# A change to a kernel

A Trainium2 kernel in Tile for eight cores. Each change is traced through the code before it is run; then its result is given, and at the end why.

## The inputs

From the reference program:

~~~python
D_MODEL = 2048
BATCH = 1
SEQ = 256
DEPTH = 1
CHUNK = 64
HEAD_DIM = 64
SWA_HEADS = (D_MODEL // 2) // HEAD_DIM
SWA_KV_HEADS = 2
SWA_GROUP = SWA_HEADS // SWA_KV_HEADS
WINDOW = 128
WINDOW_CHUNKS = WINDOW // CHUNK
BAND = WINDOW_CHUNKS * CHUNK
SB_HEADS = (D_MODEL // 2) // HEAD_DIM
SB_BLOCK = 128
NUM_BUCKETS = 32
MAX_DISTANCE = 128
W_QA = SWA_HEADS * HEAD_DIM
W_KVA = SWA_KV_HEADS * HEAD_DIM
W_SB = SB_HEADS * HEAD_DIM
MIX_WIDTH = W_QA + W_SB
IN_WIDTH = W_QA + 2 * W_KVA + 3 * W_SB
SPLITS = (W_QA, W_QA + W_KVA, W_QA + 2 * W_KVA, W_QA + 2 * W_KVA + W_SB, W_QA + 2 * W_KVA + 2 * W_SB)
D_FF = -(-8 * D_MODEL // (3 * 256)) * 256
N_MOD = 6
EPS = 1e-6
kernel_name = "hybrid_swa_sink_stickbreak_adaln_block"
_drawn_inputs = setup_float32
def setup_float32(seed: int = 0) -> dict:
    key = jax.random.key(0)
    ks = jax.random.split(key, 20)
    f32 = jnp.float32
    nrm = lambda k, shape, s: jax.random.normal(k, shape, f32) * s
    return {
        "x": nrm(ks[0], (BATCH, SEQ, D_MODEL), 1.0),
        "c": nrm(ks[1], (BATCH, D_MODEL), 1.0),
        "w_ada": nrm(ks[2], (DEPTH, D_MODEL, N_MOD * D_MODEL), 0.5 * D_MODEL ** -0.5),
        "b_ada": nrm(ks[3], (DEPTH, N_MOD * D_MODEL), 0.01),
        "g_mix": 1.0 + nrm(ks[4], (DEPTH, D_MODEL), 0.02),
        "w_in": nrm(ks[5], (DEPTH, D_MODEL, IN_WIDTH), D_MODEL ** -0.5),
        "b_in": nrm(ks[6], (DEPTH, IN_WIDTH), 0.02),
        "rel_bias": nrm(ks[7], (NUM_BUCKETS, SWA_HEADS), 0.5),
        "sinks": nrm(ks[8], (DEPTH, SWA_HEADS), 1.0),
        "g_out_a": 1.0 + nrm(ks[9], (DEPTH, W_QA), 0.02),
        "g_out_b": 1.0 + nrm(ks[10], (DEPTH, W_SB), 0.02),
        "w_o": nrm(ks[11], (DEPTH, MIX_WIDTH, D_MODEL), MIX_WIDTH ** -0.5),
        "b_o": nrm(ks[12], (DEPTH, D_MODEL), 0.02),
        "g_ffn": 1.0 + nrm(ks[13], (DEPTH, D_MODEL), 0.02),
        "w_gate": nrm(ks[14], (DEPTH, D_MODEL, D_FF), D_MODEL ** -0.5),
        "w_up": nrm(ks[15], (DEPTH, D_MODEL, D_FF), D_MODEL ** -0.5),
        "w_down": nrm(ks[16], (DEPTH, D_FF, D_MODEL), D_FF ** -0.5),
        "g_final": 1.0 + nrm(ks[17], (D_MODEL,), 0.02),
    }
def setup_float32(seed=0):
    import zlib
    import numpy as np
    out = dict(_drawn_inputs(seed))
    spreads = {}
    factors = {'b_ada': 3.798,
     'g_mix': 8.0,
     'b_in': 3.714,
     'sinks': 8.0,
     'g_out_a': 8.0,
     'g_out_b': 8.0,
     'b_o': 8.0,
     'g_ffn': 8.0,
     'g_final': 2.838}
    for name, (base, spread) in spreads.items():
        noise = np.random.default_rng([zlib.crc32(name.encode()), seed]).standard_normal(out[name].shape)
        drawn = base * np.exp(spread * noise) if base else spread * noise
        out[name] = __import__('jax').numpy.asarray(drawn.astype(out[name].dtype))
    for name, factor in factors.items():
        out[name] = (out[name] * factor).astype(out[name].dtype)
    return out
def setup_inputs():
    return {k: jnp.asarray(v).astype(jnp.bfloat16) for k, v in setup_float32(0).items()}
~~~

## The kernel

This version passes the check below.

~~~python
import math
import numpy as np
import ml_dtypes
import concourse.bass as bass
from concourse import mybir
BF = mybir.dt.bfloat16
F32 = mybir.dt.float32
F16 = mybir.dt.float16
AF = mybir.ActivationFunctionType
OP = mybir.AluOpType
AX = mybir.AxisListType
ALL = ("core_a", "core_b", "hbm")
EPS = 1e-6
def input_shard_spec():
    return {
        "x": (None, None, ALL),
        "g_mix": (None, ALL),
        "w_in": (None, ALL, None),
        "rel_bias": (None, ALL),
        "sinks": (None, ALL),
        "g_out_a": (None, ALL),
        "g_out_b": (None, ALL),
        "w_o": (None, None, ALL),
        "b_o": (None, ALL),
        "g_ffn": (None, ALL),
        "w_gate": (None, None, ALL),
        "w_up": (None, None, ALL),
        "w_down": (None, ALL, None),
        "g_final": (ALL,),
    }
def t5_bucket(rel):
    n = np.abs(rel)
    nf = np.maximum(n, 1).astype(np.float32)
    scale = np.float32(math.log(128 / 8))
    large = 8 + (np.log(nf / np.float32(8)) / scale * np.float32(8)).astype(np.int32)
    large = np.minimum(large, 15)
    return (rel > 0).astype(np.int32) * 16 + np.where(n < 8, n, large)
def bucket_rows():
    rel = np.arange(320) - 191
    er = np.zeros((32, 320))
    bucket = t5_bucket(rel)
    ok = (rel >= -127) & (rel <= 127)
    er[bucket[ok], np.arange(320)[ok]] = 1
    return er.astype(ml_dtypes.bfloat16)
def kernel(tc, ins, outs):
    nc = tc.nc
    G = [list(range(8))]
    groups = nc.inline_tensor(np.eye(2).astype(np.float32), name="groups")
    edram = nc.inline_tensor(bucket_rows(), name="buckets")
    ET = mybir.EngineType
    from contextlib import ExitStack
    with ExitStack() as es:
        es.enter_context(tc.manual_schedule())
        sb = es.enter_context(tc.sbuf_pool(name="sb", bufs=1))
        pp = es.enter_context(tc.psum_pool(name="pp", bufs=8))
        dr = es.enter_context(tc.tile_pool(name="dr", bufs=1, space=bass.MemoryType.DRAM))
        sb4 = es.enter_context(tc.sbuf_pool(name="sb4", bufs=5))
        sbs = es.enter_context(tc.sbuf_pool(name="sbs", bufs=3))
        def T(shape, dt, name):
            return sb.tile(shape, dt, name=name)
        def TB(shape, dt, name):
            return sb4.tile(shape, dt, name=name, tag="big")
        def TS(shape, dt, name, tag):
            return sbs.tile(shape, dt, name=name, tag=tag)
        def bank(dt=F32):
            n = 512 if dt == F32 else 1024
            return pp.tile([128, n], dt, name="ps", tag="ps")
        def mm(out, lhsT, rhs, start, stop):
            nc.tensor.matmul(out, lhsT, rhs, start=start, stop=stop, skip_group_check=True)
        ident_t = T([128, 128], BF, "ident")
        ident = ident_t[:]
        flip = T([128, 128], BF, "flip")
        negtri16 = T([128, 128], F16, "negtri16")
        mneg = T([128, 128], BF, "mneg")
        zsel = T([128, 136], BF, "zsel")
        warm = T([128, 512], BF, "warm")
        onesb = warm[:, 0:128]
        er = T([32, 320], BF, "er")
        x_own = T([128, 2, 256], BF, "x_own")
        ccol = T([128, 16], BF, "ccol")
        ada1 = [TB([128, 4, 2, 256], BF, f"ada1{q}") for q in range(4)]
        sbw = es.enter_context(tc.sbuf_pool(name="sbw", bufs=1))
        w_in = sbw.tile([128, 2, 4352], BF, name="w_in", tag="wA")
        ada2 = sbw.tile([128, 16, 3, 256], BF, name="ada2", tag="wbig")
        adag = T([128, 16, 256], BF, "adag")
        w_o = T([128, 16, 256], BF, "w_o")
        rows1 = T([14, 128], BF, "rows1")
        rows2 = T([9, 128], BF, "rows2")
        vrow = T([1, 192], BF, "vrow")
        relb = T([32, 2], BF, "relb")
        sink = T([128, 2], BF, "sink")
        st1_r = T([128, 8, 2], F32, "st1_r")
        rkv = T([128, 8, 256], F16, "rkv")
        rqa = T([128, 8, 256], F16, "rqa")
        rqs = T([128, 8, 256], F16, "rqs")
        rks = T([128, 8, 256], F16, "rks")
        rvs = T([128, 8, 256], F16, "rvs")
        og = [T([128, 8, 260], BF, f"og{t}") for t in range(2)]
        yg = [T([128, 8, 260], BF, f"yg{t}") for t in range(2)]
        x1r = [T([128, 256], BF, f"x1r{t}") for t in range(2)]
        gr = T([128, 256], BF, "gr")
        gt2a = rkv[:].bitcast(BF)
        rk_part = rkv[:, 0:2, :].rearrange("p r f -> p (r f)")
        rk_all = rkv[:, 2:4, :].rearrange("p r f -> p (r f)")
        gt2r = T([128, 256], BF, "gt2r")
        rD0 = rks[:].bitcast(BF).rearrange("p r f -> p (r f)")
        rD1 = rvs[:].bitcast(BF)
        fin = [rqa[:].bitcast(BF), rqs[:].bitcast(BF)]
        recvs = [r[:] for r in (st1_r, rkv, rqa, rqs, rks, rvs, *og, *yg, *x1r, gr, gt2r)]
        NR = len(recvs)
        cc = es.enter_context(tc.collective(replica_groups=G, shared_outs=recvs, sems=NR + 28))
        sem_iter = iter(cc.sems)
        def bcast(dst, src, **kw):
            sem = next(sem_iter)
            inc = cc.remote_dma_broadcast_einops(dst, src, remote_sem=sem, **kw)
            cc.wait_inc(sem, inc, acquire=[dst])
        def gather(dst, src):
            bcast(dst, src, repeat="R p f -> S p R f")
        def gather_bits(dst, src):
            sem = next(sem_iter)
            I32 = mybir.dt.int32
            inc = cc.remote_dma_broadcast_einops(dst.bitcast(I32), src.bitcast(I32), remote_sem=sem, repeat="R p f -> S p R f")
            cc.wait_inc(sem, inc, acquire=[dst])
        def a2a_tok(dst, src, pat):
            bcast(dst, src, rearrange=pat, sizes={"S": 8})
        winv = ins["w_in"][0].rearrange("(b p) c -> p b c", p=128)
        nc.sync.dma_start(out=w_in[:, 0, 1280:2304], in_=winv[:, 0, 1280:2304])
        spid = nc.sync.partition_id()
        gpid = nc.gpsimd.partition_id()
        nc.scalar.dma_start(out=x_own[:], in_=ins["x"][0].rearrange("(t p) d -> p t d", p=128))
        nc.scalar.dma_start(out=ccol[:], in_=ins["c"][0].rearrange("(p k) -> p k", p=128))
        nc.scalar.dma_start(out=relb[:], in_=ins["rel_bias"][:, :])
        nc.scalar.dma_start(out=er[:], in_=edram[:, :])
        nc.scalar.preload_act_table_set("natural_log_exp_and_others")
        nc.vector.memset(warm[:], 1.0)
        wps = bank()
        def warm_up(n):
            for i in range(n):
                mm(wps[:], warm[:, 0:128], warm[:], True, True)
        warm_up(8)
        qaZ = T([128, 2, 256], F16, "qaZ")
        qsZ = T([128, 2, 256], F16, "qsZ")
        nc.vector.memset(qaZ[:], 0.0)
        nc.vector.memset(qsZ[:], 0.0)
        pn = T([128, 2, 2, 256], F16, "pn")
        nc.vector.memset(pn[:, 1, :, 0:64], 0.0)
        onesf = T([128, 128], F32, "onesf")
        nc.vector.memset(onesf[:], 1.0)
        nhalf = T([128, 2], F32, "nhalf")
        nc.vector.memset(nhalf[:], -0.5)
        for z in (ident_t, flip, negtri16, mneg, zsel):
            nc.vector.memset(z[:], 0.0)
        epsc = T([128, 1], F32, "epsc")
        nc.vector.memset(epsc[:], EPS)
        st1 = T([128, 2], F32, "st1")
        for t in range(2):
            junk = TS([128, 256], F32, f"junkx{t}", "junk")
            nc.vector.scalar_tensor_tensor(out=junk[:], in0=x_own[:, t, :], scalar=1.0, in1=x_own[:, t, :], op0=OP.mult, op1=OP.mult, accum_out=st1[:, t:t + 1])
        cact = T([128, 16], F16, "cact")
        ce = T([128, 16], F32, "ce")
        nc.scalar.activation(out=ce[:], in_=ccol[:], func=AF.Exp, scale=-1.0)
        nc.vector.tensor_scalar(ce[:], ce[:], 1.0, None, OP.add)
        nc.vector.reciprocal(out=ce[:], in_=ce[:])
        nc.vector.tensor_tensor(out=cact[:], in0=ce[:], in1=ccol[:], op=OP.mult)
        cactf = T([128, 16], F32, "cactf")
        nc.vector.tensor_tensor(out=cactf[:], in0=ce[:], in1=ccol[:], op=OP.mult)
        ones16 = T([128, 128], F16, "ones16")
        nc.vector.memset(ones16[:], 1.0)
        hist = []
        depth = [4]
        SYNC = mybir.DependencyInfo(mybir.DependencyClass.Sync, mybir.DependencyReason.DATA)
        def ld(out, in_):
            i = nc.sync.dma_start(out=out, in_=in_)
            if len(hist) >= depth[0]:
                tc.add_manual_dep(i.ins, hist[-depth[0]].ins.name, SYNC, reason="prefetch depth")
            hist.append(i)
        adav = ins["w_ada"][0].rearrange("(p k) (j c) -> p k j c", p=128, j=6)
        for q in range(4):
            for j in range(2):
                ld(ada1[q][:, :, j, :], adav[:, 4 * q:4 * q + 4, j, bass.ds(spid * 256, 256)])
        trow = T([1, 320, 2], BF, "trow")
        for h in range(2):
            ps = bank()
            mm(ps[0:1, 0:320], relb[:, h:h + 1], er[:], True, True)
            nc.vector.tensor_copy(out=trow[:, :, h], in_=ps[0:1, 0:320])
        warm_up(3)
        skew = dr.tile([640], BF, name="skew")
        nc.sync.dma_start(out=skew[:].rearrange("(p f) -> p f", p=1), in_=trow[:].rearrange("p u h -> p (u h)"))
        for lo, hi in ((1280, 2304), (2304, 3328), (1024, 1280), (0, 1024), (3328, 4352)):
            if hi - lo > 256:
                for b in range(2):
                    if lo != 1280 or b:
                        ld(w_in[:, b, lo:hi], winv[:, b, lo:hi])
            else:
                ld(w_in[:, :, lo:hi], winv[:, :, lo:hi])
                bsk = T([128, 192, 2], BF, "bsk")
                nc.sync.dma_start(out=bsk[:].rearrange("p k h -> p (k h)"), in_=bass.AP(skew[:].tensor, skew[:].offset, [[2, 128], [1, 384]]))
        def ld_ada2(j):
            for q in range(4):
                ld(ada2[:, 4 * q:4 * q + 4, j, :], adav[:, 4 * q:4 * q + 4, 2 + j, bass.ds(spid * 256, 256)])
        def r2(ap):
            return ap.rearrange("o (b p) -> (o b) p", p=128)
        gq = nc.gpsimd
        badv = ins["b_ada"][0].rearrange("(j c) -> j c", j=6)
        gq.dma_start(out=rows1[0:2, :], in_=r2(ins["g_mix"][:, :]))
        for b in range(2):
            gq.dma_start(out=rows1[2 + 6 * b:8 + 6 * b, :], in_=badv[:, bass.ds(gpid * 256 + 128 * b, 128)])
        gather(st1_r[:], st1[:])
        def select(tile, step, base, mult, op, fill):
            nc.gpsimd.affine_select(out=tile[:], in_=tile[:], pattern=[[step, 128]], compare_op=op, fill=fill, base=base, channel_multiplier=mult)
        select(ident_t, -1, 0, 1, OP.not_equal, 1.0)
        select(negtri16, 1, 0, -1, OP.is_ge, -1.0)
        select(mneg, 1, -1, -1, OP.is_ge, -30000.0)
        select(flip, 1, -127, 1, OP.not_equal, 1.0)
        kv = gpid // 4
        mine = T([128, 2], F32, "mine")
        gq.dma_start(out=mine[:], in_=groups[bass.ds(kv, 1), :].to_broadcast([128, 2]))
        bq = ins["b_in"][0]
        b3 = bq[1280:4352].rearrange("(j c) -> j c", j=3)
        gq.dma_start(out=rows2[0:3, :], in_=b3[:, bass.ds(gpid * 128, 128)])
        gq.dma_start(out=rows2[3:4, :], in_=ins["b_in"][:, bass.ds(gpid * 128, 128)])
        gq.dma_start(out=rows2[4:5, 0:64], in_=ins["b_in"][:, bass.ds(kv * 64 + 1024, 64)])
        gq.dma_start(out=rows2[4:5, 64:128], in_=ins["b_in"][:, bass.ds(kv * 64 + 1024, 64)])
        gq.dma_start(out=vrow[:, 0:64], in_=ins["b_in"][:, bass.ds(kv * 64 + 1152, 64)])
        gq.dma_start(out=vrow[:, 64:192], in_=ins["b_in"][:, bass.ds(gpid * 128 + 3328, 128)])
        gq.dma_start(out=rows2[5:6, :], in_=ins["g_out_a"][:, :])
        gq.dma_start(out=rows2[6:7, :], in_=ins["g_out_b"][:, :])
        gq.dma_start(out=rows2[7:9, :], in_=r2(ins["g_ffn"][:, :]))
        gq.dma_start(out=sink[:], in_=ins["sinks"][:, :].to_broadcast([128, 2]))
        bo_row = T([1, 256], BF, "bo_row")
        gq.dma_start(out=bo_row[:], in_=ins["b_o"][:, :])
        gsend = T([128, 256], BF, "gsend")
        gt2 = T([128, 256], BF, "gt2")
        grow = T([128, 256], BF, "grow")
        nc.vector.memset(grow[:], 0.0)
        gq.dma_start(out=grow[0:1, :], in_=ins["b_ada"][:, bass.ds(gpid * 256 + 5 * 2048, 256)])
        def late_small():
            gq.dma_start(out=gsend[:], in_=ins["g_final"][:].unsqueeze(0).to_broadcast([128, 256]))
        def cast(src, dt, name):
            t = T([128, 128], dt, name)
            nc.vector.tensor_copy(out=t[:], in_=src)
            return t
        ident16 = cast(ident, F16, "ident16")
        negones16 = T([128, 128], F16, "negones16")
        nc.vector.memset(negones16[:], -1.0)
        identf = cast(ident, F32, "identf")
        fold = T([128, 2, 16], F32, "fold")
        nc.vector.tensor_reduce(out=fold[:, 0, :], in_=ident.rearrange("p (g e) -> p g e", e=8), axis=AX.X, op=OP.add)
        nc.vector.tensor_reduce(out=fold[:, 1, :], in_=ident.rearrange("p (r a) -> p a r", a=16), axis=AX.X, op=OP.add)
        maf = T([128, 128], F32, "maf")
        nc.vector.tensor_copy(out=maf[:].rearrange("p (g e) -> p g e", e=8), in_=fold[:, 0, :].unsqueeze(2).to_broadcast([128, 16, 8]))
        nc.vector.tensor_copy(out=zsel[:, 7:135:8], in_=fold[:, 1, :])
        fold16 = T([128, 16], F16, "fold16")
        nc.vector.tensor_copy(out=fold16[:], in_=fold[:, 1, :])
        def rstd_of(ssq, n, name, w):
            ms = T([128, w], F32, name + "_ms")
            r = T([128, w], F32, name + "_r")
            nc.vector.tensor_scalar(ms[:], ssq, 1.0 / n, EPS, OP.mult, OP.add)
            nc.gpsimd.tensor_tensor(out=r[:], in0=ms[:], in1=nhalf[:, 0:w], op=OP.pow)
            return r
        def rstd_act(ssq, n, name, w):
            r = T([128, w], F32, name + "_r")
            nc.scalar.activation(out=r[:], in_=ssq, func=AF.Ln, scale=1.0 / n, bias=epsc[:, 0:1])
            nc.scalar.activation(out=r[:], in_=r[:], func=AF.Exp, scale=-0.5)
            return r
        def bcast_cols(r, name):
            d = TS([128, 2, 128], BF, name + "_d", "junk")
            nc.vector.tensor_scalar(d[:, 0, :], identf[:], r[:, 0:1], None, OP.mult)
            nc.vector.scalar_tensor_tensor(out=d[:, 1, :], in0=identf[:], scalar=r[:, 0:1], in1=d[:, 0, :], op0=OP.mult, op1=OP.subtract)
            ps = bank()
            for i in range(2):
                mm(ps[:, 0:128], onesb, d[:, i, :], i == 0, i == 1)
            o = T([128, 128], F32, name + "_b")
            nc.scalar.copy(out=o[:], in_=ps[:, 0:128])
            return o
        ssx = T([128, 2], F32, "ssx")
        nc.vector.tensor_reduce(out=ssx[:], in_=st1_r[:].rearrange("p r s -> p s r"), axis=AX.X, op=OP.add)
        rx = rstd_act(ssx[:], 2048, "rx", 2)
        xn = T([128, 2, 256], F16, "xn")
        for t in range(2):
            nc.vector.tensor_scalar(xn[:, t, :], x_own[:, t, :], rx[:, t:t + 1], None, OP.mult)
        mp1 = bank()
        def mod1(q, j):
            for b in range(2):
                for k in range(4 * q, 4 * q + 4):
                    mm(mp1[:, 2 * j + b:2 * j + b + 1], ada1[q][:, k - 4 * q, j, 128 * b:128 * b + 128], cact[:, k:k + 1], q == 0 and j == 0 and b == 0 and k == 0, k == 15)
        for q in range(2):
            for j in range(2):
                mod1(q, j)
                warm_up(1)
        xnp = bank(F16)
        for t in range(2):
            for b in range(2):
                nc.tensor.transpose(xnp[:, b * 256 + t * 128:b * 256 + t * 128 + 128], xn[:, t, b * 128:b * 128 + 128], ident16[:])
        c1p = bank(BF)
        nc.tensor.transpose(c1p[:, 0:14], rows1[:], ident[0:14, 0:14])
        cv1 = T([128, 14], F32, "cv1")
        nc.vector.tensor_copy(out=cv1[:], in_=c1p[:, 0:14])
        for q in range(2, 4):
            for j in range(2):
                mod1(q, j)
                warm_up(1 if q + j < 4 else 4)
        sh1 = T([128, 2], F32, "sh1")
        A1 = T([128, 2], F32, "A1")
        bad = cv1[:, 2:14].rearrange("p (b j) -> p j b", j=6)
        nc.vector.tensor_tensor(out=sh1[:], in0=mp1[:, 0:2], in1=bad[:, 0, :], op=OP.add)
        nc.vector.tensor_tensor(out=A1[:], in0=mp1[:, 2:4], in1=bad[:, 1, :], op=OP.add)
        nc.vector.scalar_tensor_tensor(out=A1[:], in0=A1[:], scalar=1.0, in1=cv1[:, 0:2], op0=OP.add, op1=OP.mult)
        hT = T([128, 2, 256], F16, "hT")
        for b in range(2):
            nc.vector.tensor_scalar(hT[:, b, :], xnp[:, b * 256:b * 256 + 256], A1[:, b:b + 1], sh1[:, b:b + 1], OP.mult, OP.add)
        bm = T([128, 2, 192], BF, "bm")
        for h in range(2):
            nc.gpsimd.tensor_copy(out=bm[:, h, :], in_=bsk[:, :, h])
        nc.gpsimd.memset(bm[0:64, :, 0:64], -1e30)
        nc.gpsimd.memset(bm[64:128, :, 128:192], -1e30)
        ev = [0]
        def evac(out, in_):
            ev[0] += 1
            if ev[0] % 2 == 1:
                return nc.vector.tensor_copy(out=out, in_=in_)
            return nc.scalar.copy(out=out, in_=in_)
        PROJ = {"qa": 0, "qs": 1280, "ks": 2304, "vs": 3328}
        PDST = {"qa": rqa, "qs": rqs, "ks": rks, "vs": rvs}
        stile = {}
        def proj(nm, parts=range(4)):
            base = PROJ[nm]
            if nm not in stile:
                stile[nm] = TB([128, 8, 256], F16, "s" + nm)
            s = stile[nm]
            for i in parts:
                ps = bank()
                for u in range(2):
                    for b in range(2):
                        c0 = base + 128 * (2 * i + u)
                        mm(ps[:, 256 * u:256 * u + 256], w_in[:, b, c0:c0 + 128], hT[:, b, :], u == 0 and b == 0, b == 1)
                last = evac(s[:, 2 * i:2 * i + 2, :].rearrange("p s f -> p (s f)"), ps[:])
            if i == 3:
                bcast(PDST[nm][:], s[:], rearrange="R p S f -> S p R f")
            return last
        def mod_mm(src, ps=None, ks=range(16)):
            first = ps is None
            if first:
                ps = bank()
            for b in range(2):
                for k in ks:
                    mm(ps[:, b:b + 1], src[:, k, 128 * b:128 * b + 128], cact[:, k:k + 1], first and b == 0 and k == 0, k == 15)
            return ps
        def mod_add(ps, j, name):
            o = T([128, 2], F32, name)
            nc.vector.tensor_tensor(out=o[:], in0=ps[:, 0:2], in1=bad[:, j, :], op=OP.add)
            return o
        def mod_col(src, j, name):
            return mod_add(mod_mm(src), j, name)
        def mod_rows(src, j, name, out, acc=None):
            ps = mod_mm(src, acc)
            yield
            col = mod_add(ps, j, name + "_c")
            d = TS([128, 2, 128], out.dtype, name + "_d", "junk")
            for b in range(2):
                nc.gpsimd.tensor_scalar(d[:, b, :], ident, col[:, b:b + 1], None, OP.mult)
            yield
            ps = bank()
            mm(ps[:, 0:256], onesb, d[:].rearrange("p w f -> p (w f)"), True, True)
            nc.scalar.copy(out=out, in_=ps[:, 0:256])
            yield
        def psum_sum(lhsT, r, ps):
            for R in range(8):
                mm(ps[:, 0:256], lhsT, r[:, R, :], R == 0, R == 7)
        def tree(r):
            for n in (4, 2, 1):
                last = nc.vector.tensor_tensor(out=r[:, 0:n, :], in0=r[:, 0:n, :], in1=r[:, n:2 * n, :], op=OP.add)
            return last
        def zero_padded_q(dst, r, col, act):
            ps = bank()
            psum_sum(ident, r, ps)
            if act:
                for h in range(2):
                    p = slice(64 * h, 64 * h + 64)
                    nc.scalar.activation(out=dst[p, h, :], in_=ps[p, 0:256], func=AF.Identity, bias=q8[p, col // 3:col // 3 + 1], scale=0.125)
            else:
                for c in (slice(0, 128), slice(128, 256)):
                    for h in range(2):
                        p = slice(64 * h, 64 * h + 64)
                        nc.vector.tensor_scalar(dst[p, h, c], ps[p, c], cv2[p, col:col + 1], 0.125, OP.add, OP.mult)
        def logits(t):
            nb = t + 1
            z = bank()
            for h in range(2):
                for kb in range(nb):
                    o = (h * nb + kb) * 128
                    mm(z[:, o:o + 128], ksT[:, 128 * kb:128 * kb + 128], qsZ[:, h, 128 * t:128 * t + 128], h == 0 and kb == 0, kb < t)
                    if kb == t:
                        mm(z[:, o:o + 128], ident, mneg[:], False, True)
            az.append(T([128, 256 * nb], F32, f"az{t}"))
            zs.append(z)
        def log_abs(t):
            e, z, n = az[t], zs[t], 256 * (t + 1)
            nc.scalar.activation(out=e[:], in_=z[:, 0:n], func=AF.Abs)
        def log_soft(t):
            e = az[t]
            nc.scalar.activation(out=e[:], in_=e[:], func=AF.Exp, scale=-1.0)
            nc.scalar.activation(out=e[:], in_=e[:], func=AF.Ln, bias=1.0)
        def softplus(t):
            for _ in softplus_parts(t):
                pass
        def softplus_parts(t):
            n = 256 * (t + 1)
            w = T([128, n], F16, f"sp{t}")
            nc.vector.scalar_tensor_tensor(out=w[:], in0=zs[t][:, 0:n], scalar=0.0, in1=az[t][:], op0=OP.max, op1=OP.add)
            yield
            u = T([128, n], F16, f"ls{t}")
            nc.vector.scalar_tensor_tensor(out=u[:], in0=zs[t][:, 0:n], scalar=0.0, in1=az[t][:], op0=OP.min, op1=OP.subtract)
            sp.append(w)
            ls.append(u)
            yield
        def stick(t):
            nb = t + 1
            n = 256 * nb
            spv = sp[t][:].rearrange("p (h b f) -> p h b f", h=2, b=nb)
            ps = bank()
            mm(ps[:, 0:n], ident16[:], ls[t][:], True, False)
            for h in range(2):
                for kb in range(nb):
                    o = (h * nb + kb) * 128
                    mm(ps[:, o:o + 128], negtri16[:], spv[:, h, kb, :], False, kb == t)
                    if kb < t:
                        mm(ps[:, o:o + 128], negones16[:], spv[:, h, t, :], False, True)
            a = T([128, n], F16, f"a{t}")
            nc.scalar.activation(out=a[:], in_=ps[:, 0:n], func=AF.Exp)
            at[t] = a[:].rearrange("p (h b f) -> p h b f", h=2, b=nb)
        def win_logits(t):
            nk, k0, c0 = WIN[t]
            lp = lps[t] = bank()
            for h in range(2):
                o = lp[:, 256 * h:256 * h + nk]
                mm(o, qaZ[:, h, 128 * t:128 * t + 128], kkT[:, k0:k0 + nk], h == 0, False)
            for h in range(2):
                mm(lp[:, 256 * h:256 * h + nk], flip[:], bm[:, h, c0:192], False, True)
        def win_soft(t):
            nk, k0, c0 = WIN[t]
            lv = lps[t][:].rearrange("p (h k) -> p h k", h=2)[:, :, 0:nk]
            mx = T([128, 2], F32, f"mx{t}")
            nc.vector.tensor_reduce(out=mx[:], in_=lv, axis=AX.X, op=OP.max)
            nm = T([128, 2], F32, f"nm{t}")
            nc.vector.scalar_tensor_tensor(out=nm[:], in0=mx[:], scalar=-1.0, in1=negsink[:], op0=OP.mult, op1=OP.min)
            yield
            den = T([128, 2], F32, f"den{t}")
            es_ = T([128, 2], F32, f"es{t}")
            pf = T([128, 2, 192], F16, f"pf{t}")
            for h in range(2):
                nc.scalar.activation(out=pf[:, h, 0:nk], in_=lv[:, h, :], func=AF.Exp, bias=nm[:, h:h + 1], accum_out=den[:, h:h + 1])
            sd = T([128, 2], F32, f"sd{t}")
            nc.vector.tensor_tensor(out=sd[:], in0=sinkf[:], in1=nm[:], op=OP.add)
            nc.scalar.activation(out=es_[:], in_=sd[:], func=AF.Exp)
            soft[t] = (den, es_, pf)
            yield
        def normalize(t):
            nk, k0, c0 = WIN[t]
            den, es_, pf = soft[t]
            rd = T([128, 2], F32, f"rd{t}")
            nc.vector.tensor_tensor(out=rd[:], in0=den[:], in1=es_[:], op=OP.add)
            nc.vector.reciprocal(out=rd[:], in_=rd[:])
            nc.vector.tensor_scalar(pn[:, t, 0, k0:k0 + nk], pf[:, 0, 0:nk], rd[:, 0:1], None, OP.mult)
            nc.vector.tensor_scalar(pn[:, t, 1, k0:k0 + nk], pf[:, 1, 0:nk], rd[:, 1:2], None, OP.mult)
        def v_sum(tt):
            ps = vps[tt] = bank()
            for h in range(2):
                mm(ps[:, 0:64], rk_all[:, 256 * h + 128 * tt:256 * h + 128 * tt + 128], selv[:, h, :], h == 0, False)
            for R in range(8):
                mm(ps[:, 64:192], rvs[:, R, 128 * tt:128 * tt + 128], ident, False, False)
            mm(ps[:, 0:192], onesb[0:1, :], vrow[:], False, True)
        def v_copy(tt):
            vv[tt] = T([128, 192], F16, f"vv{tt}")
            nc.scalar.copy(out=vv[tt][:], in_=vps[tt][:, 0:192])
        def probs_t(t):
            nb = t + 1
            tp = bank(F16)
            for h in range(2):
                for kb in range(nb):
                    o = (h * nb + kb) * 128
                    nc.tensor.transpose(tp[:, o:o + 128], pn[:, t, h, 128 * kb:128 * kb + 128], ident16[:])
            pT = T([128, 2, nb, 128], F16, f"pT{t}")
            nc.vector.tensor_copy(out=pT[:].rearrange("p h b f -> p (h b f)"), in_=tp[:, 0:256 * nb])
            return pT
        def attn_v(t, w1, w0):
            nb = t + 1
            ps = [bank(), bank()]
            for which, v, w in ((1, vsl, w1), (0, val, w0)):
                for h in range(2):
                    for kb in range(nb):
                        mm(ps[which][64 * h:64 * h + 64, 0:128], v(kb, h), w[:, h, kb, :], kb == 0, kb == nb - 1)
            sq = sqs[t] = T([128, 256], BF, f"sq{t}")
            nc.scalar.activation(out=sq[:, 128:256], in_=ps[1][:, 0:128], func=AF.Square)
            nc.scalar.activation(out=sq[:, 0:128], in_=ps[0][:, 0:128], func=AF.Square)
            nc.scalar.mul(out=osend[t][:, 128:256], in_=ps[1][:, 0:128], mul=cv2[:, 6:7])
            nc.vector.tensor_scalar(osend[t][:, 0:128], ps[0][:, 0:128], cv2[:, 5:6], None, OP.mult)
        def o_send(t):
            stp = lps[t][:, 510:512]
            for w in (1, 0):
                mm(stp[:, w:w + 1], sqs[t][:, 128 * w:128 * w + 128], onesb[:, 0:1], False, True)
            i = nc.vector.tensor_copy(out=osend[t][:, 256:260].bitcast(F32), in_=stp)
            gather_bits(og[t][:], osend[t][:])
            return i
        az, zs, ls, sp = [], [], [], []
        at = [None, None]
        soft = [None, None]
        WIN = ((128, 0, 64), (192, 64, 0))
        lps = [None, None]
        vps = [None, None]
        vv = [None, None]
        osend = [T([128, 260], BF, f"osend{t}") for t in range(2)]
        sqs = {}
        vsl = lambda kb, h: vv[kb][:, 64 + 64 * h:128 + 64 * h]
        val = lambda kb, h: vv[kb][:, 0:64]
        negsink = T([128, 2], F32, "negsink")
        sinkf = T([128, 2], F32, "sinkf")
        gt1 = T([128, 256], F16, "gt1")
        proj("qs")
        proj("ks", (0, 1))
        wkv = T([128, 2, 2, 128], BF, "wkv")
        for j in range(2):
            nc.vector.tensor_copy(out=wkv[:, :, :, 64 * j:64 * j + 64], in_=w_in[:, :, 1024 + 128 * j:1152 + 128 * j].rearrange("p b (h c) -> p b h c", h=2))
        proj("ks", (2, 3))
        kvs = T([128, 2, 256], F16, "kvs")
        ps = bank()
        for h in range(2):
            for b in range(2):
                mm(ps[:, 256 * h:256 * h + 256], wkv[:, b, h, :], hT[:, b, :], h == 0 and b == 0, b == 1)
        evac(kvs[:, 0, :], ps[:, 0:256])
        gate_kv = evac(kvs[:, 1, :], ps[:, 256:512])
        a2a_tok(rk_part, kvs[:].rearrange("p h t -> p (h t)"), "R (S a) f -> S (R a) f")
        c2p = bank(BF)
        nc.tensor.transpose(c2p[:, 0:9], rows2[:], ident[0:9, 0:9])
        cv2 = T([128, 9], F32, "cv2")
        nc.vector.tensor_copy(out=cv2[:], in_=c2p[:, 0:9])
        q8 = T([128, 2], F32, "q8")
        for i in range(2):
            nc.vector.tensor_scalar(q8[:, i:i + 1], cv2[:, 3 * i:3 * i + 1], 0.125, None, OP.mult)
        nc.vector.tensor_scalar(negsink[:], sink[:], -1.0, None, OP.mult)
        nc.vector.tensor_copy(out=sinkf[:], in_=sink[:])
        selk = T([128, 2, 2, 64], F16, "selk")
        selv = T([128, 2, 64], BF, "selv")
        for h in range(2):
            nc.vector.tensor_scalar(selk[:, h, :, :], ident[:, 0:64].unsqueeze(1).to_broadcast([128, 2, 64]), mine[:, h:h + 1], None, OP.mult)
            nc.vector.tensor_scalar(selv[:, h, :], ident[:, 64:128], mine[:, h:h + 1], None, OP.mult)
        gate_qa = proj("qa")
        zero_padded_q(qsZ, rqs, 0, True)
        ps = bank()
        mm(ps[0:16, :], fold16[:], rk_part, True, True)
        kv_own = T([16, 512], F16, "kv_own")
        gate_own = tree(rks)
        nc.vector.tensor_copy(out=kv_own[:], in_=ps[0:16, :])
        bcast(rk_all, kv_own[:], repeat="R a f -> S (R a) f")
        ksT = T([128, 256], F16, "ksT")
        nc.scalar.activation(out=ksT[:], in_=rks[:, 0, :], func=AF.Identity, bias=cv2[:, 1:2])
        proj("vs", (0, 1))
        logits(0)
        gate_vs = proj("vs", (2, 3))
        log_abs(0)
        log_soft(0)
        ps = bank()
        for h in range(2):
            mm(ps[:, 0:256], selk[:, h, :, :].rearrange("p g c -> p (g c)"), rk_all[:, 256 * h:256 * h + 256], h == 0, h == 1)
        kkT = T([128, 256], F16, "kkT")
        nc.vector.tensor_scalar(kkT[:], ps[:, 0:256], cv2[:, 4:5], None, OP.add)
        logits(1)
        log_abs(1)
        log_soft(1)
        zero_padded_q(qaZ, rqa, 3, False)
        depth[0] = 4
        after_vs = len(hist)
        ld_ada2(0)
        tc.add_manual_dep(hist[after_vs].ins, gate_kv.ins.name, SYNC, reason="exchanges first")
        tc.add_manual_dep(hist[after_vs + 1].ins, gate_own.ins.name, SYNC, reason="exchanges first")
        wov = ins["w_o"][0].rearrange("(k p) c -> p k c", p=128)
        for q in range(4):
            ld(w_o[:, 4 * q:4 * q + 4, :], wov[:, 4 * q:4 * q + 4, :])
        tc.add_manual_dep(hist[after_vs + 3].ins, gate_vs.ins.name, SYNC, reason="exchanges first")
        win_logits(0)
        win_logits(1)
        warm_up(1)
        soft0 = win_soft(0)
        next(soft0)
        softplus(0)
        next(soft0)
        sp1 = softplus_parts(1)
        next(sp1)
        v_sum(0)
        v_copy(0)
        v_sum(1)
        v_copy(1)
        stick(0)
        normalize(0)
        soft1 = win_soft(1)
        next(soft1)
        pT0 = probs_t(0)
        next(sp1)
        next(soft1)
        warm_up(2)
        attn_v(0, at[0], pT0)
        stick(1)
        send0 = o_send(0)
        warm_up(2)
        gt1_fill = mod_rows(ada2[:, :, 0, :], 2, "gt1", gt1[:], lps[0][:, 508:510])
        next(gt1_fill)
        normalize(1)
        next(gt1_fill)
        pT1 = probs_t(1)
        warm_up(2)
        attn_v(1, at[1], pT1)
        send1 = o_send(1)
        gated = len(hist)
        ld_ada2(2)
        ld_ada2(1)
        tc.add_manual_dep(hist[gated + 5].ins, send1.ins.name, SYNC, reason="exchanges first")
        tc.add_manual_dep(hist[gated + 3].ins, send0.ins.name, SYNC, reason="exchanges first")
        ysend = [T([128, 260], BF, f"ysend{t}") for t in range(2)]
        for b in range(2):
            nc.gpsimd.memset(ysend[0][:, 129 * b + 128:129 * b + 129], 0.0)
        x1t, wps_o = [], []
        def wo_mm(t, lo, hi):
            if lo == 0:
                wps_o.append((bank(), bank()))
            for i in range(lo, hi):
                w, R = divmod(i, 8)
                mm(wps_o[t][w][:, 0:256], og[t][:, R, 128 * w:128 * w + 128], w_o[:, i, :], R == 0, R == 7)
        ros = []
        def wo_stats(t):
            so = T([128, 2], F32, f"so{t}")
            nc.vector.tensor_reduce(out=so[:], in_=og[t][:, :, 256:260].bitcast(F32).rearrange("p r s -> p s r"), axis=AX.X, op=OP.add)
            ros.append(rstd_act(so[:], 1024, f"ro{t}", 2))
        def wo_evac(t):
            wp, ro = wps_o[t], ros[t]
            ta = TS([128, 256], F16, f"ta{t}", "junk")
            nc.vector.scalar_tensor_tensor(out=ta[:], in0=wp[0][:, 0:256], scalar=ro[:, 0:1], in1=gt1[:], op0=OP.mult, op1=OP.mult)
            nc.vector.tensor_tensor(out=ta[:], in0=ta[:], in1=xb[:, t, :], op=OP.add)
            tb = TS([128, 256], F16, f"tb{t}", "junk")
            nc.vector.scalar_tensor_tensor(out=tb[:], in0=wp[1][:, 0:256], scalar=ro[:, 1:2], in1=gt1[:], op0=OP.mult, op1=OP.mult)
            x1 = T([128, 256], BF, f"x1_{t}")
            nc.vector.tensor_tensor(out=x1[:], in0=ta[:], in1=tb[:], op=OP.add)
            jk = TS([128, 256], F32, f"jq{t}", "junk")
            nc.scalar.activation(out=jk[:], in_=x1[:], func=AF.Square, accum_out=ysend[t][:, 258:260].bitcast(F32))
            x1t.append(x1)
        def y_scale(t):
            x1 = x1t[t]
            tp = bank(BF)
            for b in range(2):
                nc.tensor.transpose(tp[:, 128 * b:128 * b + 128], x1[:, 128 * b:128 * b + 128], ident)
            nc.vector.tensor_scalar(ysend[t][:, 0:128], tp[:, 0:128], A2[:, 0:1], None, OP.mult)
            i = nc.vector.tensor_scalar(ysend[t][:, 129:257], tp[:, 128:256], A2[:, 1:2], None, OP.mult)
            return i
        wo_mm(0, 0, 4)
        next(gt1_fill)
        wo_stats(0)
        xb = TB([128, 2, 256], F16, "xb")
        gbo = T([128, 256], F16, "gbo")
        bop = bank()
        mm(bop[:, 0:256], onesb[0:1, :], bo_row[:], True, True)
        nc.vector.tensor_tensor(out=gbo[:], in0=gt1[:], in1=bop[:, 0:256], op=OP.mult)
        for t in range(2):
            nc.vector.tensor_tensor(out=xb[:, t, :], in0=gbo[:], in1=x_own[:, t, :], op=OP.add)
        wo_mm(0, 4, 16)
        a2p = mod_mm(ada2[:, :, 2, :])
        wo_evac(0)
        A2 = mod_add(a2p, 4, "A2")
        nc.vector.scalar_tensor_tensor(out=A2[:], in0=A2[:], scalar=1.0, in1=cv2[:, 7:9], op0=OP.add, op1=OP.mult)
        wo_stats(1)
        wo_mm(1, 0, 5)
        y0 = y_scale(0)
        gather_bits(yg[0][:], ysend[0][:])
        wo_mm(1, 5, 16)
        sh2p = mod_mm(ada2[:, :, 1, :], None, range(12))
        wo_evac(1)
        y_scale(1)
        mod_mm(ada2[:, :, 1, :], sh2p, range(12, 16))
        y1 = nc.vector.tensor_tensor(out=ysend[1][:, 0:258].rearrange("p (b f) -> p b f", b=2)[:, :, 128], in0=sh2p[:, 0:2], in1=bad[:, 3, :], op=OP.add)
        gather_bits(yg[1][:], ysend[1][:])
        warm_up(5)
        gv = ins["w_gate"][0].rearrange("(k p) c -> p k c", p=128)
        uv = ins["w_up"][0].rearrange("(k p) c -> p k c", p=128)
        wgu = []
        first_gu = len(hist)
        for c, (lo, n, tag, kq) in enumerate(((0, 256, "wA", 4), (256, 448, "wB", 2))):
            wc = sbw.tile([128, 16, 2 * n], BF, name=f"wgu{c}", tag=tag)
            for q in range(16 // kq):
                if c and q == 3:
                    for a in range(4):
                        ld(adag[:, 4 * a:4 * a + 4, :], adav[:, 4 * a:4 * a + 4, 5, bass.ds(spid * 256, 256)])
                for v, o in ((gv, 0), (uv, n)):
                    ld(wc[:, kq * q:kq * q + kq, o:o + n], v[:, kq * q:kq * q + kq, lo:lo + n])
            wgu.append(wc)
            depth[0] = 4
        tc.add_manual_dep(hist[first_gu + 1].ins, y0.ins.name, SYNC, reason="exchanges first")
        tc.add_manual_dep(hist[first_gu + 3].ins, y1.ins.name, SYNC, reason="exchanges first")
        wrem = sbw.tile([128, 16, 128], BF, name="wrem", tag="wrem")
        def wgu_block(k, j, g):
            if j < 2:
                return wgu[0][:, k, 256 * g + 128 * j:256 * g + 128 * j + 128]
            if j < 5:
                return wgu[1][:, k, 448 * g + 128 * (j - 2):448 * g + 128 * (j - 2) + 128]
            return wrem[:, k, :]
        wd = sbw.tile([128, 6, 2048], BF, name="wd", tag="wbig")
        dv = ins["w_down"][0]
        depth[0] = 4
        for lo, n in ((0, 1024), (1024, 1024)):
            for j in range(6):
                P = 128 if j < 5 else 64
                ld(wd[0:P, j, lo:lo + n], dv[128 * j:128 * j + P, lo:lo + n])
        nc.scalar.preload_act_table_set("silu_and_others")
        bias = T([128, 6, 2], F32, "bias")
        fT = [T([128, 6, 128], BF, f"fT{t}") for t in range(2)]
        for t in range(2):
            nc.gpsimd.memset(fT[t][64:128, 5, :], 0.0)
        gub = {}
        def gu_mm(t, j, ks):
            w = 128 + t
            if (t, j) not in gub:
                gub[t, j] = bank()
            ps = gub[t, j]
            for g in range(2 if j < 5 else 1):
                for k in ks:
                    mm(ps[:, 256 * g:256 * g + w], wgu_block(k, j, g), yg[t][:, k // 2, 129 * (k % 2):129 * (k % 2) + w], g == 0 and k == 0, k == 15)
        def token_scale(t):
            sy = T([128, 1], F32, f"sy{t}")
            nc.vector.tensor_reduce(out=sy[:], in_=yg[t][:, :, 258:260].bitcast(F32).rearrange("p r s -> p s r"), axis=AX.X, op=OP.add)
            return bcast_cols(rstd_of(sy[:], 2048, f"rf{t}", 1), f"rs{t}")
        pend = []
        def gu_flush(n):
            while len(pend) > n:
                t, j, P, gu = pend.pop(0)
                nc.vector.scalar_tensor_tensor(out=fT[t][0:P, j, :], in0=gu[0:P, 1, :], scalar=bias[0:P, j, 1:2], in1=gu[0:P, 0, :], op0=OP.add, op1=OP.mult)
        def gu_evac(t, j):
            ps = gub[t, j]
            if t == 1:
                if j < 5:
                    nc.scalar.copy(out=bias[:, j, :], in_=ps[:].rearrange("p (g f) -> p g f", g=2)[:, :, 128])
                else:
                    nc.scalar.copy(out=bias[:, j, 0:1], in_=ps[:, 128:129])
                    nc.scalar.copy(out=bias[0:64, j, 1:2], in_=ps[64:128, 128:129])
            r = rs[t]
            gu = TS([128, 2, 128], F32, f"gu{t}{j}", "gu")
            if j < 5:
                P = 128
                nc.vector.tensor_tensor(out=gu[:], in0=ps[:].rearrange("p (g f) -> p g f", g=2)[:, :, 0:128], in1=r[:].unsqueeze(1).to_broadcast([128, 2, 128]), op=OP.mult)
            else:
                P = 64
                nc.vector.tensor_tensor(out=gu[0:64, 0, :], in0=ps[0:64, 0:128], in1=r[0:64, :], op=OP.mult)
                nc.vector.tensor_tensor(out=gu[0:64, 1, :], in0=ps[64:128, 0:128], in1=r[64:128, :], op=OP.mult)
            nc.scalar.activation(out=gu[0:P, 0, :], in_=gu[0:P, 0, :], func=AF.Silu, bias=bias[0:P, j, 0:1])
            pend.append((t, j, P, gu))
            gu_flush(1)
        rs = [None, None]
        def c0(t, q):
            for j in (0, 1):
                gu_mm(t, j, range(4 * q, 4 * q + 4))
        c0(0, 0)
        c0(1, 0)
        c0(0, 1)
        rs[0] = token_scale(0)
        c0(1, 1)
        c0(0, 2)
        rs[1] = token_scale(1)
        c0(1, 2)
        for j in (0, 1):
            for t in (1, 0):
                gu_mm(t, j, range(12, 16))
            for t in (1, 0):
                gu_evac(t, j)
        nc.gpsimd.memset(wd[64:128, 5, :], 0.0)
        for q in range(8):
            for g in range(2):
                nc.gpsimd.tensor_copy(out=wrem[:, 2 * q:2 * q + 2, 64 * g:64 * g + 64], in_=wgu[1][:, 2 * q:2 * q + 2, 448 * g + 384:448 * g + 448])
        gacc = T([128, 256], F32, "gacc")
        gacc16 = T([128, 256], F16, "gacc16")
        for k in range(16):
            o = gacc16 if k == 15 else gacc
            nc.vector.scalar_tensor_tensor(out=o[:], in0=adag[:, k, :], scalar=cactf[:, k:k + 1], in1=gacc[:] if k else grow[:], op0=OP.mult, op1=OP.add)
        for q in range(6):
            for t in (1, 0):
                for j in range(2, 6):
                    gu_mm(t, j, (2 * q, 2 * q + 1))
        gps = gub[0, 5][:, 256:512]
        mm(gps, ones16[:], gacc16[:], False, True)
        nc.scalar.copy(out=gt2[:], in_=gps)
        late_small()
        for t in (1, 0):
            for j in range(2, 6):
                gu_mm(t, j, range(12, 16))
                gu_evac(t, j)
        gu_flush(0)
        nc.scalar.preload_act_table_set("natural_log_exp_and_others")
        pD = {t: TB([128, 2048], BF, f"pD{t}") for t in (1, 0)}
        def down(t, n, pieces, mid=None):
            w = 512 // pieces
            for u in range(pieces):
                c = slice(512 * n + w * u, 512 * n + w * u + w)
                ps = bank()
                for j in range(6):
                    mm(ps[:, 0:w], fT[t][:, j, :], wd[:, j, c], j == 0, j == 5)
                    if mid and u == 0 and j == 1:
                        mid()
                if t == 0:
                    nc.vector.tensor_tensor(out=pD[t][:, c], in0=ps[:, 0:w], in1=gt2a.rearrange("p r f -> p (r f)")[:, c], op=OP.mult)
                else:
                    nc.scalar.copy(out=pD[t][:, c], in_=ps[:, 0:w])
        sem1, incs = next(sem_iter), []
        def d_send(t, lo=0, hi=2048):
            if t == 1:
                for o in range(lo // 256, hi // 256):
                    incs.append(cc.remote_dma_broadcast_einops(
                        rD1[o::8], pD[t][:, 256 * o:256 * o + 256], remote_sem=sem1,
                        rearrange="R (S a) f -> S a R f", sizes={"S": 8},
                    ))
                if hi == 2048:
                    cc.wait_inc(sem1, sum(incs), acquire=[rD1])
            else:
                c = slice(lo, hi)
                a2a_tok(rD0[:, c], pD[t][:, c], "R (S a) f -> S (R a) f")
        def d_stat(t, xs):
            jk = TS([128, 256], F32, f"jk{t}", "junk")
            s2 = T([128, 1], F32, f"s2_{t}")
            nc.scalar.activation(out=jk[:], in_=xs, func=AF.Square, accum_out=s2[:])
            x2 = T([128, 256], F32, f"x2_{t}")
            (nc.gpsimd if t else nc.vector).tensor_tensor(out=x2[:], in0=xs, in1=gr[:], op=OP.mult)
            return x2, s2
        def d_sum_pe():
            ps = bank()
            mm(ps[:, 0:256], ident, x1r[0][:], True, False)
            for o in range(8):
                mm(ps[:, 0:256], zsel[:, 7 - o:135 - o], rD0[:, 256 * o:256 * o + 256], False, o == 7)
            return ps[:, 0:256]
        def d_sum_dve():
            a = T([128, 4, 256], F16, "dsum")
            nc.vector.tensor_tensor(out=a[:], in0=rD1[:, 0:4, :], in1=rD1[:, 4:8, :], op=OP.add)
            yield
            nc.vector.tensor_tensor(out=a[:, 0:2, :], in0=a[:, 0:2, :], in1=a[:, 2:4, :], op=OP.add)
            nc.vector.tensor_tensor(out=a[:, 0, :], in0=a[:, 0, :], in1=a[:, 1, :], op=OP.add)
            yield
            xt = T([128, 256], F32, "xt1")
            nc.vector.tensor_tensor(out=xt[:], in0=a[:, 0, :], in1=gt2r[:], op=OP.mult)
            nc.vector.tensor_tensor(out=xt[:], in0=xt[:], in1=x1r[1][:], op=OP.add)
            yield xt[:]
        def d_rstd(t, s2):
            ps = bank()
            mm(ps[:, 0:1], maf[:], s2[:], True, True)
            return rstd_act(ps[:, 0:1], 2048, f"r2_{t}", 1)
        def out_rows(t):
            return outs[0][0][128 * t:128 * t + 128, :].rearrange("(S a) (o f) -> (a o) S f", S=8, o=8)
        gt2x = T([128, 256], BF, "gt2x")
        i = nc.gpsimd.tensor_copy(out=gt2x[:], in_=gt2[:])
        tc.add_manual_dep(i.ins, hist[-4].ins.name, SYNC, reason="weights first")
        gather(gt2a, gt2x[:])
        a2a_tok(gt2r[:], gt2x[:], "R (S a) f -> S (a R) f")
        for u in range(2):
            a2a_tok(x1r[u][:], x1t[u][:], "R (S a) f -> S (a R) f")
        a2a_tok(gr[:], gsend[:], "R (S a) f -> S (a R) f")
        for n in range(4):
            down(1, n, 2 if n == 3 else 1)
            d_send(1, 512 * n, 512 * n + 512)
        ds = d_sum_dve()
        next(ds)
        next(ds)
        x2, s2 = d_stat(1, next(ds))
        one = {}
        def rstd_one():
            one["r"] = d_rstd(1, s2)
        down(0, 0, 1)
        d_send(0, 0, 512)
        down(0, 1, 1)
        d_send(0, 512, 1024)
        down(0, 2, 1)
        d_send(0, 1024, 1536)
        down(0, 3, 2, rstd_one)
        fo1 = T([128, 256], BF, "fo1")
        nc.scalar.mul(out=fo1[:], in_=x2[:], mul=one["r"][:, 0:1])
        quarter = [slice(32 * u, 32 * u + 32) for u in range(4)]
        gather(fin[1][quarter[0]], fo1[quarter[0]])
        d_send(0, 1536, 1792)
        d_send(0, 1792, 2048)
        for p in quarter[1:]:
            gather(fin[1][p], fo1[p])
        for p in quarter:
            nc.sync.dma_start(out=out_rows(1)[p], in_=fin[1][p])
        x2, s2 = d_stat(0, d_sum_pe())
        r = d_rstd(0, s2)
        fo0 = T([128, 256], BF, "fo0")
        nc.scalar.mul(out=fo0[:, 0:128], in_=x2[:, 0:128], mul=r[:, 0:1])
        nc.vector.tensor_scalar(fo0[:, 128:256], x2[:, 128:256], r[:, 0:1], None, OP.mult)
        pieces = [slice(0, 16), slice(16, 32), *quarter[1:]]
        for p in pieces:
            gather(fin[0][p], fo0[p])
        for u, p in enumerate(pieces):
            (nc.scalar, nc.sync)[u % 2].dma_start(out=out_rows(0)[p], in_=fin[0][p])
~~~

## The check

Each version is built for the chip and then run in the instruction-level simulator with its race detector on. The run must end, and the outputs must be finite and agree with the reference within bounds. A version can fail by a data race, a semaphore race, a deadlock, NaN or inf, wrong values, a read of memory that it has not written, or a refusal by the build. The simulator fills memory that was never written with NaN and refuses most reads of bytes that still belong to an earlier tile. Tile gives a tile its slot at its first write; tiles of one tag take their slots in the order in which the code first writes them, while other ready work may be reordered; a deadlock over slots is found when the kernel is built.

## Change 1, to the kernel above

~~~diff
--- before.py
+++ after.py
@@ -26,7 +26,6 @@
         "w_gate": (None, None, ALL),
         "w_up": (None, None, ALL),
         "w_down": (None, ALL, None),
-        "g_final": (ALL,),
     }
 def t5_bucket(rel):
     n = np.abs(rel)
@@ -106,7 +105,7 @@
         rD0 = rks[:].bitcast(BF).rearrange("p r f -> p (r f)")
         rD1 = rvs[:].bitcast(BF)
         fin = [rqa[:].bitcast(BF), rqs[:].bitcast(BF)]
-        recvs = [r[:] for r in (st1_r, rkv, rqa, rqs, rks, rvs, *og, *yg, *x1r, gr, gt2r)]
+        recvs = [r[:] for r in (st1_r, rkv, rqa, rqs, rks, rvs, *og, *yg, *x1r, gt2r)]
         NR = len(recvs)
         cc = es.enter_context(tc.collective(replica_groups=G, shared_outs=recvs, sems=NR + 28))
         sem_iter = iter(cc.sems)
@@ -229,13 +228,10 @@
         gq.dma_start(out=sink[:], in_=ins["sinks"][:, :].to_broadcast([128, 2]))
         bo_row = T([1, 256], BF, "bo_row")
         gq.dma_start(out=bo_row[:], in_=ins["b_o"][:, :])
-        gsend = T([128, 256], BF, "gsend")
         gt2 = T([128, 256], BF, "gt2")
         grow = T([128, 256], BF, "grow")
         nc.vector.memset(grow[:], 0.0)
         gq.dma_start(out=grow[0:1, :], in_=ins["b_ada"][:, bass.ds(gpid * 256 + 5 * 2048, 256)])
-        def late_small():
-            gq.dma_start(out=gsend[:], in_=ins["g_final"][:].unsqueeze(0).to_broadcast([128, 256]))
         def cast(src, dt, name):
             t = T([128, 128], dt, name)
             nc.vector.tensor_copy(out=t[:], in_=src)
@@ -783,7 +779,6 @@
         gps = gub[0, 5][:, 256:512]
         mm(gps, ones16[:], gacc16[:], False, True)
         nc.scalar.copy(out=gt2[:], in_=gps)
-        late_small()
         for t in (1, 0):
             for j in range(2, 6):
                 gu_mm(t, j, range(12, 16))
@@ -847,14 +842,14 @@
             return rstd_act(ps[:, 0:1], 2048, f"r2_{t}", 1)
         def out_rows(t):
             return outs[0][0][128 * t:128 * t + 128, :].rearrange("(S a) (o f) -> (a o) S f", S=8, o=8)
+        ld(gr[:].rearrange("(a o) f -> a o f", o=8), ins["g_final"][:].rearrange("(o f) -> o f", o=8).unsqueeze(0).to_broadcast([16, 8, 256]))
         gt2x = T([128, 256], BF, "gt2x")
         i = nc.gpsimd.tensor_copy(out=gt2x[:], in_=gt2[:])
-        tc.add_manual_dep(i.ins, hist[-4].ins.name, SYNC, reason="weights first")
+        tc.add_manual_dep(i.ins, hist[-5].ins.name, SYNC, reason="weights first")
         gather(gt2a, gt2x[:])
         a2a_tok(gt2r[:], gt2x[:], "R (S a) f -> S (a R) f")
         for u in range(2):
             a2a_tok(x1r[u][:], x1t[u][:], "R (S a) f -> S (a R) f")
-        a2a_tok(gr[:], gsend[:], "R (S a) f -> S (a R) f")
         for n in range(4):
             down(1, n, 2 if n == 3 else 1)
             d_send(1, 512 * n, 512 * n + 512)
~~~

### Trace

1. The hunks, in order.
   - `input_shard_spec` loses `"g_final": (ALL,)`, so each core gets all 2048 values.
   - `recvs` loses `gr`, so `NR` goes from 14 to 13 and `sems` from 42 to 41.
   - `gsend` [128,256] BF, `late_small` and its gpsimd DMA go.
   - A new `ld(gr[:].rearrange("(a o) f -> a o f", o=8), ...to_broadcast([16, 8, 256]))` runs on the sync queue and is appended to `hist`.
   - `hist[-4]` becomes `hist[-5]`.
   - The all-to-all into `gr` goes, with its semaphore and its `wait_inc`.

2. Is the input complete on each core? `c`, `w_ada`, `b_ada` and `b_in` are absent from the spec and are indexed by global offset (`gpid * 256 + 5 * 2048`), so an absent name means a replicated input. `ins["g_final"][:]` is then [2048], "(o f) -> o f" gives [8,256], and the broadcast gives [16,8,256]. The destination view is also [16,8,256], both BF. Shapes agree.

3. Are the values meant for `gr` the same? The old pattern "R (S a) f -> S (a R) f" put rank R's 256 values at partition 8a+R. The new view intends partition 8a+o to hold `g_final[256*o : 256*o+256]`. With o=R these match, and `out_rows` with "(a o) S f" uses the same order.

4. Do the semaphores suffice? Takers from `sem_iter` before the change are `st1_r` 1, `rk_part` and `rk_all` 2, the projections 4, `og`/`yg` 4, `sem1` 1, `gt2a` 1, `gt2r` 1, `x1r` 2, `gr` 1, `d_send(0)` 5, `fin[1]` 4, `fin[0]` 5: 31 of 42. Afterwards it is 30 of 41. The unused remainder is unchanged, and every core drops the same call, so later pairings stay aligned.

5. Does `hist[-5]` still name the same load? Before, the end of `hist` was the 12 `wd` loads, and -4 was the second half's j=2. One append follows, so -5 is that same load. The new load itself depends on the former `hist[-4]`, also j=2, which waits on nothing that follows it. No cycle arises.

6. Are readers of `gr` ordered? `d_stat` reads `in1=gr[:]` on gpsimd for t=1 and on vector for t=0. Both follow the `ld` in code, and `gr` is an ordinary tile with one local writer, so the dependency is tracked provided that the DMA writes the bytes which the view names. The removed `wait_inc` guarded only the remote arrival. No other use of `gsend` or `late_small` is printed.

7. Does the DMA write those bytes? `gr` has one row of 256 elements per partition. The view has dims [8 rows, 16], [1 row, 8], [1, 256]. The middle dim `o` is a non-leading dim that steps whole partitions. The Trainium skill's DMA page states that such an SBUF-side pattern builds and runs but mis-addresses, since the descriptor generator takes the partition from dim 0 alone and applies later steps inside that partition's row. Its exemption is for a destination walked through a shape register, which this static view does not use.

8. By hand under that rule. a=0, o=0 writes partition 0, bytes 0 to 511 of `gr`: right. a=0, o=1 should reach partition 1 but lands in partition 0 at byte 512, past `gr`. a=7, o=3 lands in partition 56 at byte 1536, not partition 59. a=15, o=7 lands in partition 120 at byte 3584, not 127. Only partitions 0, 8, ..., 120 of `gr` are written; 112 are not, and 3584 bytes beyond `gr` in 16 partitions are overwritten.

9. Could the pattern collapse? The source has step 0 over `a` and step 256 over `o`, which cannot merge. The three dims must stay on both sides unless the builder splits the DMA. The printed lines do not show such a split.

10. What reads the gap? `d_stat(1, ...)` multiplies all 128 partitions of `xs` by `gr[:]`. No other line writes `gr`, since the exchange is gone, so 112 partitions are never written. The stray bytes could also damage the tiles allocated after `gr`, whose placement is not printed.

11. Space shrinks by 512 bytes per partition; nothing arises there.

12. Ranking: the read of unwritten `gr` rows in `d_stat` holds on every schedule if the DMA follows the stated addressing; damage to neighbouring tiles is secondary. The residual doubt is a simulator or builder that treats the view as flat partitions, in which case all other checks close. The forecast is a read of memory that was never written.

Verdict before the run: it reads memory that it has not written, or goes out of bounds (chance of passing: 45 in 100).

### Result

The version read memory that it had not written, or went out of bounds.

~~~text
concourse.bass_interp.WorkerFailure: Worker process crashed during simulation: 1 (exit code 1), 2 (exit code 1), 3 (exit code 1), 4 (exit code 1), 5 (exit code 1), 6 (exit code 1), 7 (exit code 1), 8 (exit code 1)
Worker 1 raised ValueError: gr_147: access pattern [[2048, 16], [1, 2048]] at element offset 0, with 2-byte elements, spans bytes [0, 4096) of each partition, counted from the tensor's first byte there, but the tensor's bytes there are [0, 512). On trn2 a run past the end does not wrap into the next partition: it lands on whatever is allocated after the tensor in the same one. Keep the access inside the tensor, or allocate one tensor that covers the whole range
(The other workers' errors are in this exception's `raised`, and on stderr.)
~~~

## Trying a fix

Steps 7 and 8 found this fault. In the message, [2048, 16] is `a` stepping eight rows of `gr_147`, and [1, 2048] is `o` and `f` run together: 4096 bytes in a partition that holds 512. Each block of eight partitions needs its own DMA.

~~~diff
--- before.py
+++ after.py
@@ -843,8 +843,9 @@
         def out_rows(t):
             return outs[0][0][128 * t:128 * t + 128, :].rearrange("(S a) (o f) -> (a o) S f", S=8, o=8)
-        ld(gr[:].rearrange("(a o) f -> a o f", o=8), ins["g_final"][:].rearrange("(o f) -> o f", o=8).unsqueeze(0).to_broadcast([16, 8, 256]))
+        for a in range(16):
+            ld(gr[8 * a:8 * a + 8, :], ins["g_final"][:].rearrange("(o f) -> o f", o=8))
         gt2x = T([128, 256], BF, "gt2x")
         i = nc.gpsimd.tensor_copy(out=gt2x[:], in_=gt2[:])
-        tc.add_manual_dep(i.ins, hist[-5].ins.name, SYNC, reason="weights first")
+        tc.add_manual_dep(i.ins, hist[-20].ins.name, SYNC, reason="weights first")
         gather(gt2a, gt2x[:])
         a2a_tok(gt2r[:], gt2x[:], "R (S a) f -> S (a R) f")
~~~

Each load has both sides [8, 256] and takes partitions from dim 0, so 16 loads fill all 128 rows with `g_final[256*o : 256*o+256]` at partition 8a+o. Sixteen appends turn the old `hist[-4]` into `hist[-20]`, the same `wd` load. The new risk is the number of DMA completions that `d_stat` waits on, but `rows2` already has several loads before one reader. The 13 receive buffers stay aligned, so a pass is likely. Chance of passing: 88 in 100.

The patched version passed the check.

The run confirms that sixteen row-block loads on `nc.sync` fill `gr` and that outputs agree with the reference; the patched version was not run on a chip. The patch cures the fault and keeps the local load of `g_final`. It gives up the single DMA: each of the sixteen also takes the prefetch dependency in `ld`. The sentence "Each block of eight partitions needs its own DMA" is too strict: eight loads into `gr[o::8, :]`, one for each `o`, would also step partitions in dim 0 alone; that form was not run. The move to `hist[-20]` was not tested alone. No other printed place shows this slip.

## Why change 1 failed

An SBUF-side DMA pattern takes its partition from dim 0 alone, and later steps run on along that same partition, past the end of the tensor's row if they are long enough; the Trainium skill's DMA page states it. A run on a chip would go wrong too: the page reports that such a DMA builds, runs and writes unrelated SBUF bytes. Before the change, `gsend` was loaded with dim 0 stepping one partition, and the exchange `a2a_tok(gr[:], gsend[:], ...)` placed the rows in `gr`.

The trace in hindsight. Steps 7 and 8 decided it. Step 9 is false in part: "The three dims must stay on both sides". The reported destination has two dims, since `o` and `f` merged. This leaves the finding intact. Step 2 is also false in part: `c` is absent from the spec but is loaded whole, not indexed by a global offset; its conclusion stands. Step 12 ranked the read of unwritten `gr` rows first; the refusal came at the out-of-bounds write itself. Its doubt about flat partitions is settled: the simulator applies the dim 0 rule. Damage to neighbouring tiles, raised in step 10, was not run.

To carry over. When the SBUF side of a DMA, source or destination, is rearranged by splitting the partition axis, check that only dim 0 steps partitions, and compare the bytes that the later dims span together with the tile's row.
